# A stack of sequence mixers, gated feed-forward blocks and hybrid attention layers

A Trainium2 kernel in raw Bass, and a series of changes to it. Each change is traced through the code, then its result is given.

The kernel turns a plan of stages into one instruction stream per engine, and each `Stage` carries the semaphore counts that hold when it begins. SP streams weight slabs into the two halves of `W`, PE multiplies them against `H` or a branch result into the PSUM banks, and ACT and DVE evacuate those banks into overlapping views of `ARENA`. `w_ready` and `slab_used` order the slabs, `full` and `freed` order the banks, and further semaphores such as `hidden`, `silu_done` and `ml_mask` order the steps inside a stage. The residual stays in `X`, and the final stage stores it after the last norm.

## The inputs

The reference program's inputs, by name, type and shape:

~~~text
x: float32 [1, 512, 1024]
mix0_norm: float32 [1, 1024]
mix0_w_in: float32 [1, 1024, 2560]
lru_conv_w: float32 [1, 4, 512]
lru_conv_b: float32 [1, 512]
lru_wa: float32 [1, 8, 64, 64]
lru_ba: float32 [1, 512]
lru_wx: float32 [1, 8, 64, 64]
lru_bx: float32 [1, 512]
lru_lambda: float32 [1, 512]
sconv_w: float32 [1, 3, 512]
sconv_b: float32 [1, 512]
mix0_w_out: float32 [1, 1024, 1024]
mix1_norm: float32 [1, 1024]
mix1_w_in: float32 [1, 1024, 2568]
sgu_norm: float32 [1, 512]
sgu_w: float32 [1, 8, 128, 128]
sgu_b: float32 [1, 8, 128]
fox_bf: float32 [1, 8]
mix1_w_out: float32 [1, 1024, 1024]
ffn_norm: float32 [2, 1024]
ffn_up: float32 [2, 1024, 5632]
ffn_conv_w: float32 [2, 3, 5632]
ffn_conv_b: float32 [2, 5632]
ffn_down: float32 [2, 2816, 1024]
final_norm: float32 [1024]
c_2: float32 [1, 1024]
ctx_2: float32 [1, 256, 1024]
c_ctx_2: float32 [1024]
w_mod_2: float32 [2, 1024, 3072]
b_mod_2: float32 [2, 3072]
norm_g_2: float32 [2, 1024]
w_in_2: float32 [2, 1024, 9744]
da_lam_q_2: float32 [2, 2, 64]
da_lam_k_2: float32 [2, 2, 64]
da_norm_g_2: float32 [2, 128]
ml_conv_w_2: float32 [2, 3, 1024]
ml_conv_b_2: float32 [2, 1024]
ml_gate_b_2: float32 [2, 2, 2, 4]
ml_norm_g_2: float32 [2, 128]
na_rpb_2: float32 [2, 8, 15, 31]
w_br_2: float32 [2, 3, 512, 1024]
w_out_2: float32 [2, 1024, 1024]
final_g_2: float32 [1024]
~~~

## The kernel

This version passes the check below. Parts that the changes do not touch are left out, as marked.

~~~python
from contextlib import ExitStack, contextmanager
import numpy as np
import concourse.bass as bass
from concourse import mybir
F32 = mybir.dt.float32
ALU = mybir.AluOpType
ACT = mybir.ActivationFunctionType
AX = mybir.AxisListType.X
P = 128
D = 1024
KT = D // P
T = 512
TC = 256
TA = T + TC
SLAB = 256
F = 2816
FT = F // P
FI = F // SLAB
BW = 512
LAYERS = 2
EPS = 1e-6
BIG = 1e30
DIN = 19 * BW + 16
PARAMS = [("mix0_norm", 8), ("lru_conv", 4 * 5), ("lru_ba", 4), ("lru_bx", 4), ("lru_lambda", 4),
          ("sconv", 4 * 4), ("mix1_norm", 8), ("ffn_norm0", 8), ("ffn_norm1", 8), ("final_norm", 8),
          ("ffn_conv0", FI * 16), ("ffn_conv1", FI * 16), ("c", 16), ("b_mod", 96), ("norm_g", 32),
          ("da_g", 2), ("ml_conv", 2 * 8 * 4), ("ml_g", 2), ("final_g", 8),
          ("fox_bf", 1), ("gate_bi", 2), ("gate_bf", 2)]
PCOL, _n = {}, 0
for _name, _c in PARAMS:
    PCOL[_name] = _n
    _n += _c
NPARAM = _n
ROWS = {"lam_q": 0, "lam_k": 256, "sgu_norm": 512}
NROW = 1024
class Stage:
    def __init__(self, kind, base, prev, evs=(), at="H", ctx=False, layer=0, nt=4, mode="", src="", g="",
                 n=0, name="", jobs=(), passes=()):
        self.kind, self.base, self.prev = kind, base, prev
        self.evs, self.at, self.ctx, self.layer, self.nt = evs, at, ctx, layer, nt
        self.mode, self.src, self.g = mode, src, g
        self.n = n
        self.name, self.jobs, self.passes = name, jobs, passes
    def __getitem__(self, key):
        return self.base.get(key, 0)
class Own:
    def __init__(self, eng, sem):
        self.eng, self.sem, self.n, self.reg = eng, sem, 0, None
    def mark(self, ins):
        ins.then_inc(self.sem, 1)
        self.n += 1
    def wait(self):
        v = self.n if self.reg is None else self.reg[0] * self.reg[1] + self.n
        self.eng.wait_ge(self.sem, v)
    def link(self, ins):
        self.mark(ins)
        self.wait()
    @contextmanager
    def loop(self, count, per):
        start = self.n
        with self.eng.Fori(0, count) as i:
            self.reg = (i, per)
            yield i
            assert self.n - start == per, (self.n - start, per)
        self.n, self.reg = start + count * per, None
def plan_stages():
    base, out = {}, []
    def add(kind, counts, **args):
        out.append(Stage(kind, dict(base), out[-1] if out else None, **args))
        for k, v in counts.items():
            base[k] = base.get(k, 0) + v
    def full(*bs, n=1):
        return {("full", b): n for b in bs}
    def free(*bs, n=1):
        return {("free", b): n for b in bs}
    def norm(mode, src, g, ctx=False, layer=0, **kw):
        bs = (6, 7) if ctx else (6,)
        add("norm", {**full(*bs), **free(*bs), "sq": 8, "rs": len(bs),
                     **({"hr": 8} if mode in ("H", "mod") else {"xn": 8})},
            mode=mode, src=src, g=g, ctx=ctx, layer=layer, **kw)
    def units(evs, at, ctx=False, layer=0, **kw):
        n = len(evs)
        add("units", {"it": n, "w8": 2 * n, **full(0, 2, n=n), **free(0, 1, 2, 3, n=n),
                      **(full(1, 3, n=n) if ctx else {}), **(free(4, 5, n=n) if ctx else {})},
            evs=evs, ctx=ctx, layer=layer, at=at, **kw)
    def tok(evs, nt=4, **kw):
        n = len(evs)
        add("tok", {"it": n, "w8": 2 * n, **full(*range(nt - 1), n=n), **free(*range(nt), n=n)},
            evs=evs, nt=nt, **kw)
    def attn(name, jobs, **kw):
        use, nj, ex = {0: 0, 1: 0}, 0, 0
        for n, j in enumerate(jobs):
# ... lines 93 to 140 left out
        def branch(keys, rest, v):
            if ctx:
                units(keys + rest, at="H", ctx=True, layer=l)
            else:
                units(keys, at="H", ctx=True, layer=l)
                units(rest, at="H", ctx=False, layer=l)
            tok([v], nt=6, layer=l)
        def merge(n):
            add("merge", {"it": 4, "w8": 4, **full(0, 2, n=4), **free(0, 1, 2, 3, n=4),
                          **(full(1, 3, n=4) if ctx else {}), **(free(4, 5, n=4) if ctx else {}),
                          "gate": 12 if ctx else 8}, n=n, ctx=ctx, layer=l)
# ... lines 152 to 190 left out
                lat = qb < 4
                jobs.append(dict(comps=[dict(slot=len(jobs) % 2, po=64 * (h % 2))], head=h, tile=h // 2,
                                 q0=128 * qb, k0=0 if lat else T, nk=TA if lat else TC,
                                 qcol=128 * qb if lat else 128 * (qb - 4), first=qb in (0, 4),
                                 last=qb in (3, 5), nq=512 if lat else 256, causal=False, raw=not lat, dv=64,
                                 po=64 * (h % 2), qb=qb))
        attn(f"na{l}", jobs, layer=l)
        merge(2)
        units(["mres", "mres"], at="ACC", ctx=ctx, layer=l)
    norm("X", "res", "final_g")
    add("store", {})
    return out
def build(nc, x, ctx_in, w8, wd, wb, wf_in, wg_in, params, rows, lru_w, sgu_w, sgu_b, rope, rot, nbias, out):
    stages = plan_stages()
    cx = ExitStack()
    def sb(name, shape):
        return cx.enter_context(nc.sbuf_tensor(name, shape, F32))
    sems = {}
    def sem(name):
        if name not in sems:
            sems[name] = cx.enter_context(nc.semaphore(name))
        return sems[name]
    X = sb("X", [P, KT, T])
    XC = sb("XC", [P, KT, TC])
    H = sb("H", [P, KT, TA])
    W = sb("W", [P, 2, 11 * SLAB])
    PC = sb("PC", [P, NPARAM])
    PR = sb("PR", [P, NROW])
    RST = sb("RST", [P, TA])
    IDENT = sb("IDENT", [P, P])
    ONES = sb("ONES", [P, P])
    SEL = sb("SEL", [8, 8, P])
    MCAUS = sb("MCAUS", [P, P])
    MFWD = sb("MFWD", [P, P])
    MBWD = sb("MBWD", [P, P])
    EPSC = sb("EPSC", [P, 1])
    SC = sb("SC", [P, KT, 2])
    MODT = sb("MODT", [P, LAYERS, 24, 2])
    MG = sb("MG", [P, KT, 2])
    LAM = sb("LAM", [P, LAYERS, 8])
    DAG = sb("DAG", [P, LAYERS])
    SMALL = sb("SMALL", [P, 64])
    ARENA = sb("ARENA", [P, 29600])
    ROT = sb("ROT", [P, P])
    WFS = sb("WFS", [P, KT, 8])
    WGS = sb("WGS", [P, KT, 16])
    PS = cx.enter_context(nc.psum_tensor("PS", [P, 8, 512], F32))
    def bank(b, n=512, p0=0, p1=P):
        if n <= 512:
            return PS[p0:p1, b, 0:n]
        return PS[p0:p1, b:b + 2, :].rearrange("p a b -> p (a b)")[:, 0:n]
    class Carve:
        def __init__(self, at=0):
            self.at = at
        def __call__(self, *shape, parts=P):
            n = int(np.prod(shape))
            v = ARENA[0:parts, self.at:self.at + n]
            self.at += n
            assert self.at <= 29600, self.at
            if len(shape) == 2:
                v = v.rearrange("p (a b) -> p a b", a=shape[0])
            if len(shape) == 3:
                v = v.rearrange("p (a b c) -> p a b c", a=shape[0], b=shape[1])
            return v
    cv = Carve()
    XA, GA, CP, YB, RG, IG, AG, TH, HS, PV = (cv(4, T) for _ in range(10))
    Y = cv(8, T)
    LRUW = cv(8, P)
    NSP = cv(8, 4)
    cv = Carve()
    HID = cv(FT, T)
    CB, SG = cv(4, T), cv(2, T)
    cv = Carve()
    UU, FQ, FK, FV, GT, GSQ = (cv(4, T) for _ in range(6))
    WT = cv(8, P)
    FROW = cv(4, T)
    FCQ = cv(4, 8)
    FT1, FAT, FE, FL = cv(2, T), cv(4, T), cv(2, T), cv(2, T)
    GMS = cv(4, 8)
    OY = cv(8, T)
    BS = cv(P)
    cv = Carve()
    ACC = cv(8, TA)
    Q, K, Z = (cv(4, TA) for _ in range(3))
    V = cv(6, BW)
    YT = cv(4, TA)
    scratch = cv.at
    AT, E_, L_ = cv(6, T), cv(2, TA), cv(2, TA)
    NB = cv(2, 14 * 64)
# ... lines 280 to 282 left out
    GB, TM = cv(3, T), cv(T)
    cv = Carve(scratch)
    CV = cv(2, TA)
    BZ = cv(T)
    BZC = cv(T)
# ... lines 288 to 291 left out
    AC = cv(12, 8)
    cv = Carve(shared)
    DM, ZM = cv(2, T), cv(2, T)
    MK, EM, RCP, TMP = cv(4, P), cv(T), cv(T), cv(T)
    assert cv.at <= shared + 6 * TA, cv.at
    MSQ = ARENA[:, shared:shared + 2 * TA].rearrange("p (a b) -> p a b", a=2)
    def pc(name, i=0):
        c = PCOL[name] + i
        return PC[:, c:c + 1]
# ... lines 301 to 303 left out
    w_ready = [sem(f"w_ready{s}") for s in range(2)]
    slab_used = [sem(f"slab_used{s}") for s in range(2)]
    full = [sem(f"full{b}") for b in range(8)]
    freed = [sem(f"freed{b}") for b in range(8)]
    h_ready, x_normed = sem("h_ready"), sem("x_normed")
    sq_ready, rstd_ready = sem("sq_ready"), sem("rstd_ready")
    def wait_loaded(eng):
        eng.wait_ge(loaded, 4 * 16)
        eng.wait_ge(loaded_pool, 4 * 16)
    def wait(eng, s, v):
        if not (isinstance(v, int) and v <= 0):
            eng.wait_ge(s, v)
    def repeat(eng, n, first, body):
        if first or n == 1:
            body(0)
        if n > 1:
            with eng.Fori(int(first), n) as i:
                body(i)
    def wait_unit(eng, st, u, b, ctx):
        if b >= 4 or (not ctx and b % 2 == 1):
            eng.wait_ge(slab_used[b - 4 if b >= 4 else b // 2], st["it"] + u + 1)
        else:
            eng.wait_ge(full[b], st["full", b] + u + 1)
    def wait_free(eng, st, b, j):
        wait(eng, freed[b], j + st["free", b])
    def pe_unit(pe, st, u, src, ctx, ready=None, kb=KT, banks=(0, 1)):
        for s in banks:
            pe.wait_ge(w_ready[s], (u + st["it"]) * 16 + 16)
            for m in range(2):
                b = 2 * s + m
                wait_free(pe, st, b, u)
                for k in range(kb):
                    if ready and s == banks[0] and m == 0:
                        pe.wait_ge(ready[0], ready[1](k))
                    mm = pe.matmul(PS[:, b, :], W[:, s, k * SLAB + m * P:k * SLAB + m * P + P],
                                   src[:, k, 0:T], start=k == 0, stop=k == kb - 1)
                mm.then_inc(slab_used[s] if m == 1 and not ctx else full[b], 1)
            if ctx:
                wait_free(pe, st, 4 + s, u)
                for m in range(2):
                    for k in range(kb):
                        mm = pe.matmul(PS[:, 4 + s, m * TC:(m + 1) * TC],
                                       W[:, s, k * SLAB + m * P:k * SLAB + m * P + P],
                                       src[:, k, T:TA], start=k == 0, stop=k == kb - 1)
                mm.then_inc(slab_used[s], 1)
    def pe_mod(pe, st):
        pe.wait_ge(sem("sc_ready"), 1)
        def step(i):
            for s in range(2):
                pe.wait_ge(w_ready[s], i * 16 + (st["it"] * 16 + 16))
                if s == 0:
                    wait_free(pe, st, 0, i)
                for m in range(2):
                    c = 2 * (2 * s + m)
                    for k in range(KT):
                        mm = pe.matmul(PS[:, 0, c:c + 2], W[:, s, k * SLAB + m * P:k * SLAB + m * P + P],
                                       SC[:, k, :], start=k == 0, stop=k == KT - 1)
                mm.then_inc(slab_used[s], 1)
        repeat(pe, 12, True, step)
    def pe_norm(pe, st):
        for k in range(KT):
            pe.wait_ge(sq_ready, st["sq"] + k + 1)
            if k == 0:
                wait_free(pe, st, 6, 0)
                if st.ctx:
                    wait_free(pe, st, 7, 0)
            mm = pe.matmul(PS[:, 6, :], ONES[:, :], H[:, k, 0:T], start=k == 0, stop=k == KT - 1)
            if k == KT - 1:
                mm.then_inc(full[6], 1)
            if st.ctx:
                mm = pe.matmul(PS[:, 7, 0:TC], ONES[:, :], H[:, k, T:TA], start=k == 0, stop=k == KT - 1)
                if k == KT - 1:
                    mm.then_inc(full[7], 1)
    def pe_units(pe, st):
# ... lines 378 to 382 left out
            if st.evs[0] == "mres":
                for b in (2, 3, 5) if st.ctx else (2, 3):
                    wait_free(pe, st, b, 0)
            elif st.prev.kind == "attn":
                src = OY
                for b in range(4):
                    wait_free(pe, st, b, 0)
                pe.wait_ge(freed[6], st["free", 6])
            else:
                pe.wait_ge(sem("y_ready"), 4)
                for b in range(4):
                    wait_free(pe, st, b, 0)
        first = any(st["free", b] == 0 for b in range(6 if st.ctx else 4))
        repeat(pe, len(st.evs), first, lambda u: pe_unit(pe, st, u, src, st.ctx, ready))
    def pe_tok(pe, st):
        pe.wait_ge(h_ready, st["hr"])
        for u in range(len(st.evs)):
            for s in range(2):
                pe.wait_ge(w_ready[s], (st["it"] + u) * 16 + 16)
                for t in range(st.nt):
                    if s == 0:
                        wait_free(pe, st, t, u)
                    for k in range(4):
                        mm = pe.matmul(PS[:, t, :], H[:, 4 * s + k, t * P:(t + 1) * P],
                                       W[:, s, k * BW:(k + 1) * BW],
                                       start=s == 0 and k == 0, stop=s == 1 and k == 3)
                    if t == st.nt - 1:
                        mm.then_inc(slab_used[s], 1)
                    elif s == 1:
                        mm.then_inc(full[t], 1)
    def pe_lru(pe, st):
        pe.wait_ge(sem("lru_w"), 16 * 8)
        for m in range(4):
            wait_free(pe, st, m, 0)
        for m in range(4):
            for g in range(2):
                b = (2 * m + g) % 4
                wait_free(pe, st, b, m // 2)
                pe.matmul(PS[:, b, :], LRUW[:, 4 * g + m, :], XA[:, m, :],
                          start=True, stop=True).then_inc(full[b], 1)
    def pe_up(pe, st):
        with pe.Fori(0, FI) as i:
            pe_unit(pe, st, i, H, False, (h_ready, lambda k: st["hr"] - 8 + k + 1))
    def pe_down(pe, st):
        half = FT // 2
        with pe.Fori(0, 2) as i:
            for q in range(2):
                for s in range(2):
                    pe.wait_ge(w_ready[s], i * 32 + (st["it"] + q) * 16 + 16)
                    pe.wait_ge(sem("hidden"), st["hid"] - FT + half * (s + 1))
                    for m in range(2):
                        b = 2 * q + m
# ... lines 435 to 472 left out
    def attn_bufs(st):
        if st.name == "fox":
            return FQ, FK, FV, FAT, FE, FL
        return Q, K, V, AT, E_, L_
    def pe_attn(pe, st):
        q_, k_, v_, at_, e_, l_ = attn_bufs(st)
        jobs = st.jobs
        def scores(j):
            if st.name == "fox" and j["qb"] == 0:
                wait_free(pe, st, 7, j["head"])
                pe.matmul(PS[:, 7, :], SEL[:, j["head"], :], FROW[0:8, 3, :], start=True,
                          stop=True).then_inc(full[7], 1)
            for c, use in zip(j["comps"], j["use"]):
                b, po, nk, k0 = 2 * c["slot"], c["po"], j["nk"], j["k0"]
# ... lines 487 to 492 left out
        def transposes(j):
            pe.wait_ge(sem(f"probs_{st.name}"), j["n"] + 1)
            wait_free(pe, st, 4, j["n"])
            slot = j["comps"][0]["slot"]
            for kb in range(j["nk"] // P):
                mm = pe.transpose(bank(4, j["nk"])[:, kb * P:(kb + 1) * P],
                                  e_[:, slot, kb * P:(kb + 1) * P], IDENT[:, :])
            mm.then_inc(full[4], 1)
# ... lines 501 to 529 left out
    def pe_rope(pe, st):
        pe.wait_ge(sem(f"rope_loaded{st.layer}"), 32)
        for n in range(8):
            b, buf = 6 + n % 2, (Q, K)[n // 4]
            wait_free(pe, st, b, n // 2)
            pe.matmul(PS[:, b, :], ROT[:, :], buf[:, n % 4, 0:T], start=True, stop=True).then_inc(full[b], 1)
    def pe_merge(pe, st):
        wait_y(pe, st)
        with pe.Fori(0, 4) as i:
            pe_unit(pe, st, i, H, st.ctx, None, KT, banks=(0,))
            pe_unit(pe, st, i, YT, st.ctx, None, 4, banks=(1,))
    def wait_y(pe, st):
        if st.n == 1:
            pe.wait_ge(sem(f"ml_y{st.layer}"), 4)
        elif st.n == 0:
            pe.wait_ge(sem(f"da_y{st.layer}"), 8 if st.ctx else 4)
        else:
            pe.wait_ge(freed[6], st["free", 6])
# ... lines 548 to 565 left out
    def pe_mlstm(pe, st):
# ... lines 567 to 569 left out
        for ps in st.passes:
# ... lines 571 to 575 left out
            pe.matmul(PS[:, 6, 0:nq], row, (B0, B1)[d][0:8, q0:q0 + nq], start=True,
                      stop=True).then_inc(full[6], 1)
            def qk(i):
                s_, t0, t1, _ = ps["blocks"][i]
                n = n0 + i
                wait_free(pe, st, n % 2, n // 2)
                pe.matmul(PS[:, n % 2, t0:t1], K[:, h, s_ * P:(s_ + 1) * P], Q[:, h, q0 + t0:q0 + t1],
                          start=True, stop=True).then_inc(full[n % 2], 1)
            qk(0)
            nb = len(ps["blocks"])
# ... lines 586 to 598 left out
    def pe_mlout(pe, st):
        for h in range(4):
            pe.wait_ge(sem(f"ml_sq{st.layer}"), h + 1)
            wait_free(pe, st, 6, h)
            pe.matmul(PS[:, 6, :], ONES[:, :], MSQ[:, h % 2, 0:T], start=True, stop=True).then_inc(full[6], 1)
            if st.ctx:
                wait_free(pe, st, 7, h)
                pe.matmul(PS[:, 7, 0:TC], ONES[:, :], MSQ[:, h % 2, T:TA], start=True,
                          stop=True).then_inc(full[7], 1)
    def act_norm(act, own, st):
        for m in range(KT):
# ... lines 610 to 614 left out
            else:
                act.wait_ge(freed[m % 4], st.prev["free", m % 4] + m // 4 + 1)
                if st.ctx and st.prev.ctx:
                    c = 4 + m % 4 // 2
                    act.wait_ge(freed[c], st.prev["free", c] + m // 4 + 1)
            ins = act.activation(H[:, m, 0:T], X[:, m, :], ACT.Square)
            if st.ctx:
# ... lines 622 to 642 left out
    def act_units(act, own, st):
        for u, ev in enumerate(st.evs):
            if ev == "xa":
                for m in range(4):
                    wait_unit(act, st, u, m, False)
                    act.activation(XA[:, m, :], PS[:, m, :], ACT.Identity, bias=pc("lru_conv", 5 * m + 4),
                                   scale=pc("lru_conv", 5 * m + 3)).then_inc(sem("xa_scaled"), 1)
            elif ev in ("ga", "u"):
                dst = GA if ev == "ga" else UU
                for m in range(4):
                    wait_unit(act, st, u, m, False)
                    act.activation(dst[:, m, :], PS[:, m, :], ACT.Gelu_apprx_tanh).then_inc(freed[m], 1)
            elif ev in ("az", "cz", "bo"):
                fn = ACT.Sigmoid if ev == "bo" else ACT.Silu
                for s in range(2):
# ... lines 658 to 660 left out
                    if st.ctx:
                        wait_unit(act, st, u, 4 + s, True)
                        act.activation(Z[:, 2 * s:2 * s + 2, T:TA],
                                       PS[:, 4 + s, :].rearrange("p (a b) -> p a b", a=2),
                                       fn).then_inc(freed[4 + s], 1)
            elif ev == "bz":
                for s in range(2):
                    for b in (2 * s, 2 * s + 1, 4 + s)[:2 + st.ctx]:
                        wait_unit(act, st, u, b, st.ctx)
                        act.activation(PS[:, b, :], PS[:, b, :], ACT.Silu).then_inc(sem(f"bz{st.layer}"), 1)
            elif ev in ("bq", "bk"):
                dst, c0 = (Q, 0) if ev == "bq" else (K, 4)
                n0 = conv_no(st, u)
                for b in (2, 3, 5):
                    act.wait_ge(freed[b], st["free", b])
                for m in range(4):
                    w = 4 * (8 * st.layer + c0 + m)
                    wait_unit(act, st, u, m, st.ctx)
                    ins = act.activation(CV[:, m % 2, 0:T], PS[:, m, :], ACT.Identity,
                                         bias=pc("ml_conv", w + 3), scale=pc("ml_conv", w + 1))
                    if st.ctx:
                        c = 4 + m // 2
                        wait_unit(act, st, u, c, True)
                        ins = act.activation(CV[:, m % 2, T:TA], PS[:, c, m % 2 * TC:(m % 2 + 1) * TC],
                                             ACT.Identity, bias=pc("ml_conv", w + 3),
                                             scale=pc("ml_conv", w + 1))
                    ins.then_inc(sem(f"cv_scaled{st.layer}"), 1)
# ... lines 688 to 695 left out
    def conv_no(st, u):
        if st.layer == 0:
            return 4 * u
        return 0 if st.evs[u] == "bk" else 4
    def act_tok(act, own, st):
        for u, ev in enumerate(st.evs):
            if ev == "g":
                for t in range(4):
                    wait_tok(act, st, u, t)
                    act.activation(GT[:, t, :], PS[:, t, :], ACT.Gelu_apprx_tanh).then_inc(freed[t], 1)
        if st.evs[0] == "g":
            for t in range(4):
                act.wait_ge(sem("sgu_ms"), t + 1)
                own.link(act.activation(GMS[:, t, :], GMS[:, t, :], ACT.Ln, bias=EPSC[:, 0:1], scale=1.0 / 64))
                act.activation(GMS[:, t, :], GMS[:, t, :], ACT.Exp, scale=-0.5).then_inc(sem("sgu_rs"), 1)
    def wait_tok(eng, st, u, t):
        if t == st.nt - 1:
            eng.wait_ge(slab_used[1], st["it"] + u + 1)
        else:
            eng.wait_ge(full[t], st["full", t] + u + 1)
    def act_lru(act, own, st):
        for m in range(4):
# ... lines 718 to 722 left out
        act.wait_ge(sem("lru_sp"), 1)
        for m in range(4):
            act.wait_ge(freed[2 * m % 4], st["free", 2 * m % 4] + m // 2 + 1)
            act.activation(AG[:, m, :], RG[:, m, :], ACT.Exp, scale=NSP[:, 6, m:m + 1])
            act.activation(TH[:, m, :], RG[:, m, :], ACT.Tanh, scale=NSP[:, 7, m:m + 1]).then_inc(sem("lru_a"), 1)
        for m in range(4):
            act.wait_ge(sem("lru_t"), m + 1)
            act.activation(TH[:, m, :], TH[:, m, :], ACT.Sqrt).then_inc(sem("lru_s"), 1)
    def act_up(act, own, st):
        cb, sg, hid = (sem(n) for n in ("cb_scaled", "silu_done", "hidden"))
        base = PCOL[f"ffn_conv{st.layer}"]
        with act.Fori(0, FI) as i:
            for m in range(4):
                wait_unit(act, st, i, m, False)
                act.activation(CB[:, m, :], PS[:, m, :], ACT.Identity,
                               bias=PC[:, bass.ds(i * 16 + (base + 4 * m + 3), 1)],
                               scale=PC[:, bass.ds(i * 16 + (base + 4 * m + 2), 1)]).then_inc(cb, 1)
            for m in range(2):
                act.wait_ge(freed[m], i + (st["free", m] + 1))
                act.activation(SG[:, m, :], CB[:, m, :], ACT.Silu).then_inc(sg, 1)
            act.wait_ge(hid, i * 2 + (st["hid"] + 2))
    def act_foxgate(act, own, st):
        z, lz = FROW[0:8, 0, :], FROW[0:8, 1, :]
        act.wait_ge(full[6], st["full", 6] + 1)
        act.activation(z, PS[0:8, 6, :], ACT.Identity, bias=PC[0:8, PCOL["fox_bf"]:PCOL["fox_bf"] + 1],
                       ).then_inc(freed[6], 1)
        act.wait_ge(freed[6], st["free", 6] + 1)
        own.link(act.activation(lz, z, ACT.Abs))
        own.link(act.activation(lz, lz, ACT.Exp, scale=-1.0))
        act.activation(lz, lz, ACT.Ln, bias=1.0).then_inc(sem("fox_l"), 1)
    SCALE = 0.125
    def col(base, j, ci):
        c = base + 4 * (j["n"] % 2) + ci
        return SMALL[:, c:c + 1]
    def act_attn(act, own, st):
# ... lines 758 to 760 left out
        def exps(j):
            for ci, (c, use) in enumerate(zip(j["comps"], j["use"])):
                s, nk = c["slot"], j["nk"]
                act.wait_ge(sem(f"max_{name}"), j["n"] * len(j["comps"]) + ci + 1)
                if j["raw"]:
                    act.activation(e_[:, s, 0:nk], bank(2 * s, nk), ACT.Exp, bias=col(0, j, ci), scale=SCALE,
                                   accum_out=col(16, j, ci)).then_inc(freed[2 * s], 1)
                else:
                    act.activation(e_[:, s, 0:nk], l_[:, s, 0:nk], ACT.Exp, bias=col(0, j, ci),
                                   accum_out=col(16, j, ci)).then_inc(sem(f"exp_{name}"), 1)
        def evac(j):
            act.wait_ge(full[4], st["full", 4] + j["n"] + 1)
            nkb = j["nk"] // P
            act.activation(at_[:, 0:nkb, j["qcol"]:j["qcol"] + P],
                           bank(4, j["nk"]).rearrange("p (a b) -> p a b", b=P), ACT.Copy).then_inc(freed[4], 1)
        def post(j):
            nq, o = j["nq"], j["out"]
            act.wait_ge(full[6], st["full", 6] + o + 1)
            act.activation(l_[:, 0, 0:nq], PS[:, 6, 0:nq], ACT.Square).then_inc(sem(f"o_sq_{name}"), 1)
            act.wait_ge(full[7], st["full", 7] + o + 1)
            act.activation(l_[:, 1, 0:nq], PS[:, 7, 0:nq], ACT.Ln, bias=EPSC[:, 0:1],
                           scale=1.0 / P).then_inc(freed[7], 1)
            act.wait_ge(freed[7], st["free", 7] + o + 1)
            act.activation(l_[:, 1, 0:nq], l_[:, 1, 0:nq], ACT.Exp, scale=-0.5).then_inc(sem(f"o_rs_{name}"), 1)
# ... lines 785 to 794 left out
    def act_merge(act, own, st):
        with act.Fori(0, 4) as i:
            for m, b in enumerate((0, 1, 4)[:2 + st.ctx]):
                wait_unit(act, st, i, b, st.ctx)
                act.wait_ge(freed[(2, 3, 5)[m]], i + st["free", (2, 3, 5)[m]])
                act.activation(GB[:, m, :], PS[:, b, :], ACT.Sigmoid).then_inc(freed[b], 1)
# ... lines 801 to 807 left out
        act.wait_ge(freed[7], st["free", 7] + 2)
        own.link(act.activation(LF[0:8, :], LX[0:8, :], ACT.Abs))
        own.link(act.activation(LF[0:8, :], LF[0:8, :], ACT.Exp, scale=-1.0))
        act.activation(LF[0:8, :], LF[0:8, :], ACT.Ln, bias=1.0).then_inc(sem(f"ml_l{st.layer}"), 1)
    def act_mlstm(act, own, st):
        dz, mk, dab = (sem(f"{n}{st.layer}") for n in ("decay", "ml_mask", "den_abs"))
        act.wait_ge(freed[0], st["free", 0])
        for ps in st.passes:
            h, d, nq, n0, p = ps["h"], ps["d"], ps["nq"], ps["n0"], ps["p"]
            act.wait_ge(full[6], st["full", 6] + p + 1)
            act.wait_ge(freed[2], st["free", 2] + p)
            act.activation(EM[:, 0:nq], PS[:, 6, 0:nq], ACT.Exp, scale=-1.0).then_inc(freed[6], 1)
            act.wait_ge(mk, p + 1)
            for i, (s_, t0, t1, j) in enumerate(ps["blocks"]):
                n = n0 + i
                ac = AC[:, 6 * d + s_, 4 * d + h:4 * d + h + 1]
                wait(act, freed[n % 2], st["free", n % 2] + n // 2)
                if j is None:
                    ins = act.activation(DM[:, n % 2, t0:t1], PS[:, 4, t0:t1], ACT.Exp, bias=ac, scale=-1.0)
                else:
                    ins = act.activation(DM[:, n % 2, j * P:(j + 1) * P], MK[:, j, :], ACT.Exp, bias=ac,
                                         scale=-1.0)
                    r0, r1 = (t0 + P, t1) if d == 0 else (t0, t1 - P)
                    if r1 > r0:
                        ins = act.activation(DM[:, n % 2, r0:r1], PS[:, 4, r0:r1], ACT.Exp, bias=ac, scale=-1.0)
                ins.then_inc(dz, 1)
            act.wait_ge(full[2], st["full", 2] + p + 1)
            act.activation(TMP[:, 0:nq], PS[:, 3, 0:nq], ACT.Abs).then_inc(dab, 1)
    def act_mlout(act, own, st):
        act.wait_ge(freed[2], st["free", 2])
        n = TA if st.ctx else T
        for h in range(4):
            act.activation(MSQ[:, h % 2, 0:n], YT[:, h, 0:n], ACT.Square).then_inc(sem(f"ml_sq{st.layer}"), 1)
            wait(act, sem(f"ml_y{st.layer}"), h)
            for b, t0, t1 in ((6, 0, T), (7, T, TA))[:1 + st.ctx]:
# ... lines 843 to 872 left out
    def dve_mod(dve, own, st):
# ... lines 874 to 900 left out
        with dve.Fori(0, 12) as i:
            dve.wait_ge(slab_used[1], i + (st["it"] + 1))
            dve.tensor_tensor(flat[:, bass.ds(i * 8, 8)], PS[:, 0, 0:8],
                              PC[:, bass.ds(i * 8 + PCOL["b_mod"], 8)], ALU.add).then_inc(freed[0], 1)
    def dve_units(dve, own, st):
        for u, ev in enumerate(st.evs):
# ... lines 907 to 916 left out
            elif ev in ("cp", "q", "k"):
                dst = {"cp": CP, "q": FQ, "k": FK}[ev]
                for m in range(4):
                    wait_unit(dve, st, u, m, False)
                    dve.tensor_copy(dst[:, m, :], PS[:, m, :]).then_inc(freed[m], 1)
            elif ev == "vb":
                for m in range(4):
                    wait_unit(dve, st, u, m, False)
                    dve.wait_ge(freed[m], st["free", m] + u)
                    dve.tensor_tensor(PV[:, m, :], PS[:, m, :], CP[:, m, :], ALU.mult).then_inc(freed[m], 1)
# ... lines 927 to 1057 left out
    def dve_down(dve, own, st):
        for q in range(4):
            for m in range(2):
                b, k = 2 * (q % 2) + m, 2 * q + m
                if m:
                    dve.wait_ge(slab_used[1], st["it"] + q + 1)
                else:
                    dve.wait_ge(full[b], st["full", b] + q // 2 + 1)
                dve.tensor_tensor(X[:, k, :], PS[:, b, :], X[:, k, :], ALU.add).then_inc(freed[b], 1)
    def dve_foxgate(dve, own, st):
        z, lz, lf, cum = (FROW[0:8, i, :] for i in range(4))
        dve.wait_ge(sem("fox_l"), 1)
        own.link(dve.tensor_scalar(lf, z, 0.0, None, ALU.min))
        own.link(dve.tensor_tensor(lf, lf, lz, ALU.subtract))
        own.link(dve.memset(lz, 0.0))
        dve.tensor_tensor_scan(cum, lf, lz, 0.0, ALU.add, ALU.add).then_inc(sem("fox_cum"), 1)
        dve.wait_ge(full[7], st["full", 7] + 1)
        dve.tensor_copy(FCQ[:, :, :].rearrange("p a b -> p (a b)"), PS[:, 7, 0:32]).then_inc(freed[7], 1)
    def dve_sgu(dve, own, st):
        for t in range(4):
            dve.wait_ge(full[t], st["full", t] + 1)
            dve.tensor_tensor(OY[:, t, :], PS[:, t, :], UU[:, t, :], ALU.mult).then_inc(freed[t], 1)
# ... lines 1080 to 1231 left out
    def dve_mlstm(dve, own, st):
        dz, mk, dab = (sem(f"{n}{st.layer}") for n in ("decay", "ml_mask", "den_abs"))
        for ps in st.passes:
# ... lines 1235 to 1238 left out
            dve.tensor_tensor(MK[:, 0:nb, :], PS[:, 4, 0:nq].rearrange("p (a b) -> p a b", b=P), mask,
                              ALU.add).then_inc(mk, 1)
            for i, (s_, t0, t1, j) in enumerate(ps["blocks"]):
                n = n0 + i
# ... lines 1243 to 1256 left out
    def dve_mlout(dve, own, st):
        n = TA if st.ctx else T
        for h in range(4):
            dve.wait_ge(sem(f"ml_rs{st.layer}"), h + 1)
            y = YT[:, h, 0:n]
            own.link(dve.scalar_tensor_tensor(out=y, in0=y, scalar=pc("ml_g", st.layer), in1=RST[:, 0:n],
                                              op0=ALU.mult, op1=ALU.mult))
            dve.tensor_tensor(y, y, Z[:, h, 0:n], ALU.mult).then_inc(sem(f"ml_y{st.layer}"), 1)
    def sp_slabs(sp, st, n, sources):
        def pair(i):
            for s, (src, size) in enumerate(sources(i)):
                wait(sp, slab_used[s], i + st["it"])
                sp.dma_start(W[:, s, 0:size], src.rearrange("a p n -> p (a n)")).then_inc(w_ready[s], 16)
        repeat(sp, n, st["it"] == 0, pair)
    def sp_stage(sp, st):
        S8 = KT * SLAB
        def both8(i):
            return [(w8[bass.ds(i * 2 + (st["w8"] + s), 1), :, :], S8) for s in range(2)]
        if st.kind == "mod":
            sp_slabs(sp, st, 12, both8)
        elif st.kind in ("units", "tok"):
            sp_slabs(sp, st, len(st.evs), both8)
        elif st.kind == "up":
            sp_slabs(sp, st, FI, both8)
        elif st.kind == "down":
            sp_slabs(sp, st, 4, lambda i: [(wd[bass.ds(i * 2 + (8 * st.layer + s), 1), :, :], 11 * SLAB)
                                           for s in range(2)])
        elif st.kind == "merge":
            sp_slabs(sp, st, 4, lambda i: [
                (w8[bass.ds(i + st["w8"], 1), :, :], S8),
                (wb[bass.ds(i + (12 * st.layer + 4 * st.n), 1), :, :], 4 * SLAB)])
        elif st.kind == "norm" and st.mode == "mod":
            if st.layer == 1:
                sp.wait_ge(sem("ml_rows0"), 1)
            sp.dma_start(WGS[:, :, :], wg_in[st.layer, :, :].rearrange("p (a b) -> p a b", a=KT)).then_inc(
                sem(f"wg_loaded{st.layer}"), 16)
        elif st.kind == "store":
            sp.wait_ge(x_normed, st["xn"])
            sp.dma_start(out, X[:, :, :]).then_inc(sem("stored"), 16)
            sp.wait_ge(sem("stored"), 16)
    PE = dict(mod=pe_mod, norm=pe_norm, units=pe_units, tok=pe_tok, lru=pe_lru, up=pe_up, down=pe_down,
              foxgate=pe_foxgate, sgu=pe_sgu, attn=pe_attn, rope=pe_rope, merge=pe_merge,
              mlgate=pe_mlgate, mlstm=pe_mlstm, mlout=pe_mlout)
    SCALAR = dict(mod=act_mod, norm=act_norm, units=act_units, tok=act_tok, lru=act_lru, up=act_up,
                  foxgate=act_foxgate, attn=act_attn, merge=act_merge, mlgate=act_mlgate,
                  mlstm=act_mlstm, mlout=act_mlout)
    VECTOR = dict(mod=dve_mod, norm=dve_norm, units=dve_units, tok=dve_tok, lru=dve_lru, up=dve_up,
# ... lines 1304 to 1307 left out
    @block.sync
    def _(sp):
        sp.dma_start(PC[:, :], params).then_inc(loaded, 16)
        sp.dma_start(PR[:, :], rows).then_inc(loaded, 16)
        for half in range(2):
            sp.dma_start(X[:, 4 * half:4 * half + 4, :], x[:, 4 * half:4 * half + 4, :]).then_inc(loaded, 16)
        for st in stages:
            sp_stage(sp, st)
    @block.gpsimd
    def _(pool):
        pool.memset(EPSC[:, :], EPS).then_inc(consts, 1)
        pool.memset(ONES[:, :], 1.0).then_inc(consts, 1)
        for v in (IDENT, MCAUS, MFWD, MBWD):
            pool.memset(v[:, :], 0.0).then_inc(consts, 1)
        pool.memset(SEL[:, :, :], 0.0).then_inc(consts, 1)
        pool.memset(LRUW[:, :, :], 0.0).then_inc(consts, 1)
        pool.wait_ge(consts, 8)
        pool.affine_select(out=IDENT[:, :], in_=IDENT[:, :], compare_op=ALU.not_equal, fill=1.0, base=0,
                           pattern=[[-1, P]], channel_multiplier=1)
        pool.affine_select(out=SEL[:, :, :], in_=SEL[:, :, :], compare_op=ALU.not_equal, fill=1.0, base=0,
                           pattern=[[-1, 8], [0, P]], channel_multiplier=1)
        pool.affine_select(out=MCAUS[:, :], in_=MCAUS[:, :], compare_op=ALU.is_ge, fill=-BIG, base=0,
                           pattern=[[-1, P]], channel_multiplier=1)
        pool.affine_select(out=MFWD[:, :], in_=MFWD[:, :], compare_op=ALU.is_ge, fill=BIG, base=0,
                           pattern=[[1, P]], channel_multiplier=-1)
        pool.affine_select(out=MBWD[:, :], in_=MBWD[:, :], compare_op=ALU.is_ge, fill=BIG, base=0,
                           pattern=[[-1, P]], channel_multiplier=1).then_inc(consts, 1)
        for half in range(2):
            pool.dma_start(XC[:, 4 * half:4 * half + 4, :], ctx_in[:, 4 * half:4 * half + 4, :]).then_inc(loaded_pool, 16)
        for src, dst in ((rot, ROT[:, :]), (wf_in.rearrange("p (a b) -> p a b", a=KT), WFS[:, :, :])):
            pool.dma_start(dst, src).then_inc(loaded_pool, 16)
        for g in range(2):
            for half in range(2):
                for q in range(2):
                    pool.dma_start(LRUW[64 * half:64 * half + 64, 4 * g + 2 * q:4 * g + 2 * q + 2,
                                        64 * half:64 * half + 64],
                                   lru_w[g, half, :, 2 * q:2 * q + 2, :]).then_inc(sem("lru_w"), 16)
        for st in stages:
            if st.kind == "foxgate":
                pool.wait_ge(h_ready, st["hr"])
                pool.dma_start(WT[:, :, :], sgu_w).then_inc(sem("sgu_loaded"), 16)
                pool.dma_start(BS[0:8, :], sgu_b).then_inc(sem("sgu_loaded"), 16)
                pool.wait_ge(sem("sgu_loaded"), 32)
                pool.affine_select(out=WT[:, :, :], in_=WT[:, :, :], compare_op=ALU.is_ge, fill=0.0, base=0,
                                   pattern=[[0, 8], [1, P]], channel_multiplier=-1).then_inc(sem("wt_masked"), 1)
            if st.kind == "rope":
                pool.wait_ge(h_ready, st["hr"])
                for dst, src in ((RC, rope[0, :, :]), (RS_, rope[1, :, :])):
                    pool.dma_start(dst[:, :], src).then_inc(sem(f"rope_loaded{st.layer}"), 16)
            if st.kind == "attn" and st.name.startswith("na"):
                pool.wait_ge(sem(f"ml_y{st.layer}"), 4)
                for h in range(8):
                    if h >= 2:
                        nj = sum(j["head"] < h - 1 for j in st.jobs)
                        pool.wait_ge(sem(f"probs_{st.name}"), nj)
                    pool.dma_start(NB[:, h % 2, :], nbias[st.layer, h, :, :]).then_inc(
                        sem(f"nb_{st.name}_{h % 2}"), 16)
    @block.scalar
    def _(act):
        own = Own(act, sem("act_step"))
        for st in stages:
            if st.kind in SCALAR:
                SCALAR[st.kind](act, own, st)
    @block.vector
    def _(dve):
        own = Own(dve, sem("dve_step"))
        for st in stages:
            if st.kind in VECTOR:
                VECTOR[st.kind](dve, own, st)
    @block.tensor
    def _(pe):
        pe.wait_ge(consts, 9)
        wait_loaded(pe)
        for st in stages:
            if st.kind in PE:
                PE[st.kind](pe, st)
    blocks.close()
    cx.close()
def _lay_out(a):
    def slabs(w, cols):
        return [w[:, c:c + SLAB].reshape(-1, P, SLAB).transpose(1, 0, 2).reshape(P, -1) for c in cols]
    def unit(w, c):
        return slabs(w, (c, c + SLAB))
    def unit_tok(w, c):
        return [w[4 * s * P:4 * (s + 1) * P, c:c + BW].reshape(4, P, BW).transpose(1, 0, 2).reshape(P, -1)
                for s in range(2)]
    even = dict(xa=0, ga=512, cp=1024, vb=2048, bp=1536)
    odd = dict(u=0, g=512, q=1024, k=1536, v=2048)
    h0 = 4 * BW
    hyb = dict(aq=0, ak=512, av=1024, az=1536, bq=h0, bk=h0 + 512, bv=h0 + 1024, bo=h0 + 1536, bz=h0 + 2048)
# ... lines 1398 to 1432 left out
    def cols(v):
        return np.asarray(v).reshape(-1, P).T
    def pad8(v):
        o = np.zeros((P, v.shape[1]), np.float32)
        o[:8] = v
        return o
# ... lines 1439 to 1475 left out
    ang = np.tile(np.repeat(ang.T, 2, 0), (2, 1)).astype(np.float32)
# ... lines 1477 to 1484 left out
def kernel(**inputs):
# ... lines 1486 to 1490 left out
    for name, v in laid.items():
        arrays[f"in_{name}"] = v
        args[name] = nc.dram_tensor(f"in_{name}", v.shape, F32, kind="ExternalInput").ap()
    out = nc.dram_tensor("out", (P, KT, T), F32, kind="ExternalOutput").ap()
# ... lines 1495 to 1499 left out
~~~

## The check

Each version is built for the chip and then run in the instruction-level simulator with its race detector on. The run must end, and the outputs must be finite and agree with the reference within bounds. A version can fail by a data race (a PSUM bank conflict among them), a semaphore race, a deadlock, NaN or inf, wrong values, a read of memory that it has not written, or a refusal by the build. The simulator fills memory that was never written with NaN and refuses most reads of bytes that still belong to an earlier tile.

## Change 1, to the kernel above

~~~diff
--- before.py
+++ after.py
@@ -732,6 +732,7 @@
         cb, sg, hid = (sem(n) for n in ("cb_scaled", "silu_done", "hidden"))
         base = PCOL[f"ffn_conv{st.layer}"]
         with act.Fori(0, FI) as i:
+            act.wait_ge(hid, i * 2 + st["hid"])
             for m in range(4):
                 wait_unit(act, st, i, m, False)
                 act.activation(CB[:, m, :], PS[:, m, :], ACT.Identity,
@@ -740,7 +741,6 @@
             for m in range(2):
                 act.wait_ge(freed[m], i + (st["free", m] + 1))
                 act.activation(SG[:, m, :], CB[:, m, :], ACT.Silu).then_inc(sg, 1)
-            act.wait_ge(hid, i * 2 + (st["hid"] + 2))
     def act_foxgate(act, own, st):
         z, lz = FROW[0:8, 0, :], FROW[0:8, 1, :]
         act.wait_ge(full[6], st["full", 6] + 1)
~~~

In `act_up`, the wait on `hidden` moves from the end of each iteration, for `i * 2 + (st["hid"] + 2)`, to its start, for `i * 2 + st["hid"]`. Two things are to be checked: whether ACT instructions after the loop stay clear of `CB` and `SG` until DVE has read them, and whether the first-iteration wait holds when `st["hid"]` is zero.

The end wait of iteration `i` asked for `i * 2 + (st["hid"] + 2)`. The start wait of iteration `i + 1` asks for `(i + 1) * 2 + st["hid"]`, the same number, and only the loop branch lies between. Of eleven waits just the last, for 22 above the base, has no successor in the loop. `SCALAR` has no `down` entry, and the printed branch of `act_norm` writes `H`, a separate tensor, after `freed[m % 4]` shows that tile `m` was updated. `dve_down` raises `freed[1]` behind `slab_used[1]`, and `pe_down` runs slab 1 only after `st["hid"] - FT + half * (s + 1)`, with `FT` 22 and `half` 11: the same 22 increments. ACT is therefore behind DVE's reads of `CB` and `SG` once the norm proceeds.

In the first iteration with a zero base the wait asks for a count of at least 0, true at once, and no earlier iteration needs guarding. With a base of 22, the earlier `up` stage has supplied every increment. Each later wait needs two more from an iteration whose six activations ACT has already issued, so no circle forms.

Verdict: it passes the check.

Result: the version passed the check.

## Change 2, to the kernel above

This one passes the check and is taken as given; a later change starts from it.

~~~diff
--- before.py
+++ after.py
@@ -34,13 +34,9 @@
 ROWS = {"lam_q": 0, "lam_k": 256, "sgu_norm": 512}
 NROW = 1024
 class Stage:
-    def __init__(self, kind, base, prev, evs=(), at="H", ctx=False, layer=0, nt=4, mode="", src="", g="",
-                 n=0, name="", jobs=(), passes=()):
+    def __init__(self, kind, base, prev, **args):
         self.kind, self.base, self.prev = kind, base, prev
-        self.evs, self.at, self.ctx, self.layer, self.nt = evs, at, ctx, layer, nt
-        self.mode, self.src, self.g = mode, src, g
-        self.n = n
-        self.name, self.jobs, self.passes = name, jobs, passes
+        self.__dict__.update(args)
     def __getitem__(self, key):
         return self.base.get(key, 0)
 class Own:
@@ -200,8 +196,11 @@
     norm("X", "res", "final_g")
     add("store", {})
     return out
-def build(nc, x, ctx_in, w8, wd, wb, wf_in, wg_in, params, rows, lru_w, sgu_w, sgu_b, rope, rot, nbias, out):
+def build(nc, x, ctx_in, w8, wd, wb, wf_in, wg_in, params, rows, lru_w, sgu_w, sgu_b, rope, rot, nbias, out,
+          stop=None, probe=None):
     stages = plan_stages()
+    if stop is not None:
+        stages = stages[:stop]
     cx = ExitStack()
     def sb(name, shape):
         return cx.enter_context(nc.sbuf_tensor(name, shape, F32))
~~~

## Change 3, on top of change 1

~~~diff
--- before.py
+++ after.py
@@ -671,8 +671,6 @@
             elif ev in ("bq", "bk"):
                 dst, c0 = (Q, 0) if ev == "bq" else (K, 4)
                 n0 = conv_no(st, u)
-                for b in (2, 3, 5):
-                    act.wait_ge(freed[b], st["free", b])
                 for m in range(4):
                     w = 4 * (8 * st.layer + c0 + m)
                     wait_unit(act, st, u, m, st.ctx)
@@ -741,6 +739,7 @@
             for m in range(2):
                 act.wait_ge(freed[m], i + (st["free", m] + 1))
                 act.activation(SG[:, m, :], CB[:, m, :], ACT.Silu).then_inc(sg, 1)
+            act.wait_ge(hid, i * 2 + (st["hid"] + 2))
     def act_foxgate(act, own, st):
         z, lz = FROW[0:8, 0, :], FROW[0:8, 1, :]
         act.wait_ge(full[6], st["full", 6] + 1)
~~~

The waits on `freed[2]`, `freed[3]` and `freed[5]` before the `bq` and `bk` evacuations are removed, and `act_up` regains its end-of-iteration wait on `hidden`. Two things are to be checked: whether earlier accesses to the `ARENA` columns under `CV` are finished when ACT writes `CV`, and whether DVE can reach the awaited `hidden` count without a later `act_up` instruction.

`CV` starts at `scratch`, column 21504. After `NB` the carve has reached 29440 of 29600, so the 1536 columns of `GB` cannot follow it; they reuse the scratch columns. `act_merge` rewrites `GB[:, m, :]` only after `freed[(2, 3, 5)[m]]`, so a release of bank 2 marks DVE's read of `GB[:, 0, :]`. In the last `merge` iteration, `i` = 3, ACT has awaited three such releases; the fourth is still to come.

The `bk` units of the next branch then write `CV[:, 0, 0:T]` behind `wait_unit` on bank 0, which is `full[0]`. `pe_unit` raises `full[0]` after `wait_free` on bank 0, a bank that ACT's own Sigmoid released; `wait_free` on bank 2 comes with slab 1, later. The deleted loop alone asked for the fourth release here, so ACT can overwrite the columns while DVE reads the gates: a data race.

The end wait in `act_up` asks for `i * 2 + (st["hid"] + 2)`, the number at the start of iteration `i + 1`, which DVE reaches before any activation there. At `i` = 10 it is 22 above the base, which `pe_down` also awaits. That loop blocks nothing.

Verdict: it fails with a data race.

Result: the version failed with a data race.

~~~text
RaceCondition: Single-core race (core 0)
WRITE(ARENA) without proper synchronization with prior op READ(ARENA) which is DVE instruction #936, but this WRITE is only synchronized with DVE instructions through #935.
Prior Instruction I-4539 : DVE TensorTensor out=[dt.float32@ARENA_set:R[DVE_tmp_4544][[29600, 128], [1, 512]]] in=[dt.float32@PS_set+1024:[[4096, 128], [1, 512]], dt.float32@ARENA_set+21504:[[29600, 128], [1, 512]]] op=AluOpType.mult  update:S[freed2]++1
Current Instruction I-1593 : ACT Activation wait:S[full0]>=92 out=[dt.float32@ARENA_set+21504:[[29600, 128], [1, 512]]] in=[dt.float32@PS_set:[[4096, 128], [1, 512]], dt.float32@PC_set+605:[[665, 128], [1, 1]], dt.float32@PC_set+603:[[665, 128], [1, 1]], 0] func=ActivationFunctionType.Identity 
~~~

## Change 4, on top of change 1

~~~diff
--- before.py
+++ after.py
@@ -732,7 +732,6 @@
         cb, sg, hid = (sem(n) for n in ("cb_scaled", "silu_done", "hidden"))
         base = PCOL[f"ffn_conv{st.layer}"]
         with act.Fori(0, FI) as i:
-            act.wait_ge(hid, i * 2 + st["hid"])
             for m in range(4):
                 wait_unit(act, st, i, m, False)
                 act.activation(CB[:, m, :], PS[:, m, :], ACT.Identity,
~~~

The wait on `hidden` at the start of each `act_up` iteration is removed, so that loop no longer waits on that semaphore. Two things are to be checked: whether DVE has finished reading an iteration's `CB` before ACT writes `CB` in the next, and whether DVE has finished reading an iteration's `SG` before ACT writes `SG` in the next.

An iteration of `act_up` writes `CB[:, 0]` to `CB[:, 3]` with four Identity activations, then reads `CB[:, 0]` and `CB[:, 1]` with two Silu ones. Without the `hidden` wait, the write of `CB[:, 0]` in iteration `i` waits only for `full[0]`. `pe_unit` raises that count after seeing `freed[0]` at `i + st["free", 0]`, exactly what ACT awaited before its Silu on `CB[:, 0]` in iteration `i - 1`. That release predates the Silu, and `act_up` never waits on the `silu_done` which the Silu raises. ACT's new write is therefore unordered against its own earlier read of `CB[:, 0]`, a data race.

`SG[:, m]` is rewritten behind `freed[m]` at `i + (st["free", m] + 1)`, a release belonging to iteration `i` itself. The `CB` write stands ahead of that wait, so it is `CB` that breaks.

The Trainium skill, "ScalarE: Activation LUTs", gives back-to-back ACTIVATEs an overlap of about 93 ns, and the Silu on `CB[:, 1]` lies between these two accesses. By that figure this pair would hardly overlap on the chip; the check's ordering rule is broken all the same.

Verdict: it fails with a data race.

Result: the version failed with a data race.

~~~text
RaceCondition: Single-core race (core 0)
WRITE(ARENA) without proper synchronization with prior op READ(ARENA) which is Activation instruction #58, but this WRITE is only synchronized with Activation instructions through #55.
Prior Instruction I-1004 : ACT Activation wait:S[freed0]>=R[Activation_tmp_1001] out=[dt.float32@ARENA_set+13312:[[29600, 128], [1, 512]]] in=[dt.float32@ARENA_set+11264:[[29600, 128], [1, 512]], 0, 1, 0] func=ActivationFunctionType.Silu  update:S[silu_done]++1
Current Instruction I-956 : ACT Activation out=[dt.float32@ARENA_set+11264:[[29600, 128], [1, 512]]] in=[dt.float32@PS_set:[[4096, 128], [1, 512]], dt.float32@PC_set:R[Activation_tmp_948][[665, 128], [1, 1]], dt.float32@PC_set:R[Activation_tmp_954][[665, 128], [1, 1]], 0] func=ActivationFunctionType.Identity  update:S[cb_scaled]++1
~~~

## Change 5, on top of change 2

~~~diff
--- before.py
+++ after.py
@@ -312,12 +312,6 @@
     def wait(eng, s, v):
         if not (isinstance(v, int) and v <= 0):
             eng.wait_ge(s, v)
-    def repeat(eng, n, first, body):
-        if first or n == 1:
-            body(0)
-        if n > 1:
-            with eng.Fori(int(first), n) as i:
-                body(i)
     def wait_unit(eng, st, u, b, ctx):
         if b >= 4 or (not ctx and b % 2 == 1):
             eng.wait_ge(slab_used[b - 4 if b >= 4 else b // 2], st["it"] + u + 1)
@@ -347,7 +341,7 @@
                 mm.then_inc(slab_used[s], 1)
     def pe_mod(pe, st):
         pe.wait_ge(sem("sc_ready"), 1)
-        def step(i):
+        with pe.Fori(0, 12) as i:
             for s in range(2):
                 pe.wait_ge(w_ready[s], i * 16 + (st["it"] * 16 + 16))
                 if s == 0:
@@ -358,7 +352,6 @@
                         mm = pe.matmul(PS[:, 0, c:c + 2], W[:, s, k * SLAB + m * P:k * SLAB + m * P + P],
                                        SC[:, k, :], start=k == 0, stop=k == KT - 1)
                 mm.then_inc(slab_used[s], 1)
-        repeat(pe, 12, True, step)
     def pe_norm(pe, st):
         for k in range(KT):
             pe.wait_ge(sq_ready, st["sq"] + k + 1)
@@ -391,8 +384,11 @@
                 pe.wait_ge(sem("y_ready"), 4)
                 for b in range(4):
                     wait_free(pe, st, b, 0)
-        first = any(st["free", b] == 0 for b in range(6 if st.ctx else 4))
-        repeat(pe, len(st.evs), first, lambda u: pe_unit(pe, st, u, src, st.ctx, ready))
+        if len(st.evs) == 1:
+            pe_unit(pe, st, 0, src, st.ctx, ready)
+        else:
+            with pe.Fori(0, len(st.evs)) as u:
+                pe_unit(pe, st, u, src, st.ctx, ready)
     def pe_tok(pe, st):
         pe.wait_ge(h_ready, st["hr"])
         for u in range(len(st.evs)):
@@ -670,8 +666,6 @@
             elif ev in ("bq", "bk"):
                 dst, c0 = (Q, 0) if ev == "bq" else (K, 4)
                 n0 = conv_no(st, u)
-                for b in (2, 3, 5):
-                    act.wait_ge(freed[b], st["free", b])
                 for m in range(4):
                     w = 4 * (8 * st.layer + c0 + m)
                     wait_unit(act, st, u, m, st.ctx)
@@ -731,6 +725,7 @@
         cb, sg, hid = (sem(n) for n in ("cb_scaled", "silu_done", "hidden"))
         base = PCOL[f"ffn_conv{st.layer}"]
         with act.Fori(0, FI) as i:
+            act.wait_ge(hid, i * 2 + st["hid"])
             for m in range(4):
                 wait_unit(act, st, i, m, False)
                 act.activation(CB[:, m, :], PS[:, m, :], ACT.Identity,
@@ -739,7 +734,6 @@
             for m in range(2):
                 act.wait_ge(freed[m], i + (st["free", m] + 1))
                 act.activation(SG[:, m, :], CB[:, m, :], ACT.Silu).then_inc(sg, 1)
-            act.wait_ge(hid, i * 2 + (st["hid"] + 2))
     def act_foxgate(act, own, st):
         z, lz = FROW[0:8, 0, :], FROW[0:8, 1, :]
         act.wait_ge(full[6], st["full", 6] + 1)
@@ -816,7 +810,7 @@
             act.wait_ge(full[6], st["full", 6] + p + 1)
             act.wait_ge(freed[2], st["free", 2] + p)
             act.activation(EM[:, 0:nq], PS[:, 6, 0:nq], ACT.Exp, scale=-1.0).then_inc(freed[6], 1)
-            act.wait_ge(mk, p + 1)
+            masked = False
             for i, (s_, t0, t1, j) in enumerate(ps["blocks"]):
                 n = n0 + i
                 ac = AC[:, 6 * d + s_, 4 * d + h:4 * d + h + 1]
@@ -824,6 +818,9 @@
                 if j is None:
                     ins = act.activation(DM[:, n % 2, t0:t1], PS[:, 4, t0:t1], ACT.Exp, bias=ac, scale=-1.0)
                 else:
+                    if not masked:
+                        act.wait_ge(mk, p + 1)
+                        masked = True
                     ins = act.activation(DM[:, n % 2, j * P:(j + 1) * P], MK[:, j, :], ACT.Exp, bias=ac,
                                          scale=-1.0)
                     r0, r1 = (t0 + P, t1) if d == 0 else (t0, t1 - P)
@@ -1266,7 +1263,11 @@
             for s, (src, size) in enumerate(sources(i)):
                 wait(sp, slab_used[s], i + st["it"])
                 sp.dma_start(W[:, s, 0:size], src.rearrange("a p n -> p (a n)")).then_inc(w_ready[s], 16)
-        repeat(sp, n, st["it"] == 0, pair)
+        if n == 1:
+            pair(0)
+        else:
+            with sp.Fori(0, n) as i:
+                pair(i)
     def sp_stage(sp, st):
         S8 = KT * SLAB
         def both8(i):
@@ -1381,6 +1382,12 @@
             if st.kind in PE:
                 PE[st.kind](pe, st)
     blocks.close()
+    if stop is not None:
+        with nc.Block() as b2:
+            @b2.sync
+            def _(sp):
+                probe(sp, sem, dict(X=X, XC=XC, H=H, Y=Y, OY=OY, YT=YT, Q=Q, K=K, V=V, Z=Z, ACC=ACC,
+                                    MODT=MODT, HS=HS, XA=XA, GT=GT, FROW=FROW, UU=UU, FQ=FQ, M0=M0), out)
     cx.close()
 def _lay_out(a):
     def slabs(w, cols):
~~~

Plain `Fori` loops replace `repeat`, the `hidden` and `mk` waits move, the `freed` waits before `bq` and `bk` go, and a probe block is added. Two things are to be checked: whether reads of `PS[:, 4]` in `act_mlstm` before the `mk` wait are ordered against PE and DVE, and whether earlier accesses to the `ARENA` columns under `CV` end before ACT writes `CV`.

In `act_mlstm`, `full[6]` stands ahead of every block, so each pass is behind PE. DVE's read of `PS[:, 4, 0:nq]` is what raises `mk`, and an unmasked block ahead of the first masked one now reads the same bank without that count. Its `freed[n % 2]` wait, for `n0` and `n0 + 1`, covers earlier passes only, so two engines can read bank 4 together. This is a fault, but its stage multiplies the `Q` and `K` that the `bq` and `bk` units have yet to produce.

Those units write `CV[:, 0, 0:T]`, at `scratch`. `GB` shares that area: past `NB` only 160 of 29600 columns remain, and `GB` needs 1536. In `act_merge`, `freed[2]` is the count that permits rewriting `GB[:, 0, :]`, so it marks DVE's read. A merge makes four such releases, and ACT has awaited three when it leaves the loop. With the `(2, 3, 5)` loop deleted, the `CV` write follows `full[0]` alone, and `pe_unit` reaches that through bank 0, before it waits for bank 2. DVE can still be reading the last gates, and the data race on these columns is met first.

Verdict: it fails with a data race.

Result: the version failed with a data race.

~~~text
RaceCondition: Single-core race (core 0)
WRITE(ARENA) without proper synchronization with prior op READ(ARENA) which is DVE instruction #936, but this WRITE is only synchronized with DVE instructions through #935.
Prior Instruction I-4531 : DVE TensorTensor out=[dt.float32@ARENA_set:R[DVE_tmp_4536][[29600, 128], [1, 512]]] in=[dt.float32@PS_set+1024:[[4096, 128], [1, 512]], dt.float32@ARENA_set+21504:[[29600, 128], [1, 512]]] op=AluOpType.mult  update:S[freed2]++1
Current Instruction I-1585 : ACT Activation wait:S[full0]>=92 out=[dt.float32@ARENA_set+21504:[[29600, 128], [1, 512]]] in=[dt.float32@PS_set:[[4096, 128], [1, 512]], dt.float32@PC_set+605:[[665, 128], [1, 1]], dt.float32@PC_set+603:[[665, 128], [1, 1]], 0] func=ActivationFunctionType.Identity 
~~~
